# A change to a kernel

A Trainium2 kernel in raw Bass. Each change is traced through the code before it is run; then its result is given, and at the end why.

## The inputs

From the reference program:

~~~python
D_MODEL = 1024
BATCH = 1
SEQ = 256
DEPTH = 2
CTX_LEN = 256
GRID_W = 64
N_MOD = 9
D_FF = 2816
FFN_RES = 0.5
POOL_WIDTH = 256
POOL_WINDOWS = (2, 4, 8, 16)
POOL_GROUP = POOL_WIDTH // 4
DN_HEADS = 4
DN_DK = 64
DN_DV = 64
DN_CONV = 5
DN_CHUNK = 64
DN_QK = DN_HEADS * DN_DK
DN_VW = DN_HEADS * DN_DV
DN_CONV_CH = 2 * DN_QK + DN_VW
ATT_HEADS = 8
ATT_KV = 2
ATT_GROUP = ATT_HEADS // ATT_KV
ATT_HD = 64
ATT_BLOCK = 128
ROPE_BASE = 10000.0
N_BRANCH = 3
MIX_WIDTH = POOL_WIDTH + DN_VW + ATT_HEADS * ATT_HD
IN_SPLITS = (POOL_WIDTH, DN_CONV_CH, DN_VW, 4 * DN_HEADS,
             ATT_HEADS * ATT_HD, ATT_KV * ATT_HD, ATT_KV * ATT_HD, N_BRANCH * D_MODEL)
IN_COLS = POOL_WIDTH + DN_CONV_CH + DN_VW + 4 * DN_HEADS + ATT_HEADS * ATT_HD + 2 * ATT_KV * ATT_HD + N_BRANCH * D_MODEL
kernel_name = "hybrid_pool_deltanet_gqa_prefix_dit"
F32 = jnp.float32
_drawn_inputs = setup_inputs
def setup_inputs(seed: int = 0) -> dict:
    key = jax.random.key(seed)
    ks = iter(jax.random.split(key, 40))
    D = D_MODEL
    nrm = lambda shape, scale: jax.random.normal(next(ks), shape, F32) * scale
    gain = lambda shape: 1.0 + nrm(shape, 0.02)
    a_log = jnp.log(jax.random.uniform(next(ks), (DEPTH, 2, DN_HEADS), F32, 1.0, 16.0))
    dt = jnp.exp(jax.random.uniform(next(ks), (DEPTH, 2, DN_HEADS), F32, np.log(1e-3), np.log(1e-1)))
    dt_bias = dt + jnp.log(-jnp.expm1(-dt))
    w_branch = jnp.concatenate([nrm((DEPTH, POOL_WIDTH, D), POOL_WIDTH ** -0.5),
                                nrm((DEPTH, DN_VW, D), DN_VW ** -0.5),
                                nrm((DEPTH, ATT_HEADS * ATT_HD, D), (ATT_HEADS * ATT_HD) ** -0.5)], axis=1)
    return {
        "x": nrm((BATCH, SEQ, D), 1.0),
        "c": nrm((BATCH, D), 1.0),
        "ctx": nrm((BATCH, CTX_LEN, D), 1.0),
        "c_ctx": nrm((D,), 1.0),
        "w_ada": nrm((DEPTH, D, N_MOD * D), 0.5 * D ** -0.5),
        "b_ada": nrm((DEPTH, N_MOD * D), 0.02),
        "norm_ffn1": gain((DEPTH, D)),
        "w_ffn1_in": nrm((DEPTH, D, 2 * D_FF), D ** -0.5),
        "w_ffn1_out": nrm((DEPTH, D_FF, D), D_FF ** -0.5),
        "norm_mix": gain((DEPTH, D)),
        "w_in": nrm((DEPTH, D, IN_COLS), D ** -0.5),
        "pool_w": nrm((DEPTH, 4, POOL_GROUP, POOL_GROUP), POOL_GROUP ** -0.5),
        "pool_scale": gain((DEPTH, POOL_WIDTH)),
        "dn_conv": nrm((DEPTH, DN_CONV, DN_CONV_CH), DN_CONV ** -0.5),
        "dn_a_log": a_log,
        "dn_dt_bias": dt_bias,
        "dn_norm": gain((DEPTH, DN_DV)),
        "q_norm": gain((DEPTH, ATT_HD)),
        "k_norm": gain((DEPTH, ATT_HD)),
        "w_branch": w_branch,
        "w_out": nrm((DEPTH, D, D), D ** -0.5),
        "norm_ffn2": gain((DEPTH, D)),
        "w_ffn2_in": nrm((DEPTH, D, 2 * D_FF), D ** -0.5),
        "w_ffn2_out": nrm((DEPTH, D_FF, D), D_FF ** -0.5),
        "norm_final": gain((D,)),
    }
def setup_inputs(seed=0):
    import zlib
    import numpy as np
    out = dict(_drawn_inputs(seed))
    spreads = {}
    factors = {'norm_ffn1': 8.0,
     'norm_mix': 8.0,
     'pool_scale': 8.0,
     'dn_norm': 8.0,
     'q_norm': 8.0,
     'k_norm': 8.0,
     'norm_ffn2': 8.0,
     'norm_final': 2.794}
    for name, (base, spread) in spreads.items():
        noise = np.random.default_rng([zlib.crc32(name.encode()), seed]).standard_normal(out[name].shape)
        drawn = base * np.exp(spread * noise) if base else spread * noise
        out[name] = __import__('jax').numpy.asarray(drawn.astype(out[name].dtype))
    for name, factor in factors.items():
        out[name] = (out[name] * factor).astype(out[name].dtype)
    return out
~~~

## The kernel

This version passes the check below. Parts that the changes do not touch are left out, as marked.

~~~python
from contextlib import ExitStack
import numpy as np
import concourse.bass as bass
from concourse import mybir
F32 = mybir.dt.float32
F32R = mybir.dt.float32r
ACT = mybir.ActivationFunctionType
ALU = mybir.AluOpType
AXX = mybir.AxisListType.X
P = 128
D = 1024
KD = D // P
LAT, CTX = 256, 256
TOK = LAT + CTX
TT = TOK // P
# ... lines 16 to 21 left out
HD = 64
# ... lines 23 to 45 left out
assert 2 * sum(ADA_ROUNDS) == ADA_REST
V_ADA, V_N1, V_NM, V_N2, V_PS, V_CONV, V_DN, V_QN, V_KN = 0, 72, 80, 88, 96, 98, 128, 129, 130
N_VEC = 131
LEVELS = (16, 32, 64)
# ... lines 50 to 56 stand in the diff
SUM_POINTS, NORM_POINTS, LAST_POINTS = 3, 9, 2
LAST_UNITS = (4, 6)
Y_ORDER = (0, 1, 4, 5, 6, 7, 2, 3)
Y_EARLY = 6
# ... lines 61 to 76 stand in the diff
    if p < 0 or p + 1 >= len(gate_plan(l)):
        return range(0)
# ... lines 79 to 83 left out
def delta_point(l, w, i):
    return head_point(l, NAT[l]) + w * DELTA_POINTS + i
# ... lines 86 to 97 left out
def build_program(nc, a):
    with ExitStack() as ctx:
# ... lines 100 to 103 left out
        class Signal:
            def __init__(self, name, *per_layer):
                self.sem = sem(name)
                self.before = [sum(per_layer[:i]) for i in range(len(per_layer))]
            def at(self, layer, n):
                return self.before[layer] + n
# ... lines 110 to 118 left out
        ada = sb("ada", [P, 2, KD * P])
# ... lines 120 to 192 left out
        amT = sb("amT", [P, 16, P], at=s)
# ... lines 194 to 196 left out
        em = sb("em", [P, 2, 4, P], at=s)
        eg = sb("eg", [P, 2, 4, P], at=s)
        wT = sb("wT", [P, 2, TT, P], at=s)
# ... lines 200 to 203 left out
        beta = sb("beta", [P, TT, 8], at=s)
# ... lines 205 to 226 left out
        quads = [slice(q * QUAD, (q + 1) * QUAD) for q in range(P // QUAD)]
        def packed(h, q):
            r = quads[q]
            out = []
            for e in range(2):
                c = q * QUAD + e * SUB
                to = sub_pack[r, :].rearrange("p (i z t e) -> p e z t i", z=2, t=8, e=2)[:, e, :, 4 * h:4 * h + 4, :]
                old = amT[r, 4 * h:4 * h + 4, c:c + SUB].rearrange("p (o t) n -> p o t n", o=1)
                out.append((to, old.to_broadcast([QUAD, 2, 4, SUB]), minus_rows(e, r)))
            return out
        def sub_halves(r0, rows, c0, cols, row_step=SUB, col_step=1):
            return bass.AP(xm, 2 * P + r0 * SUB + c0, [[8 * P, P], [(SUB + 1) * SUB // 2, 2], [row_step, rows], [col_step, cols]])
        def sub_terms(at, left):
            if left:
                return bass.AP(xm, at, [[8 * P, P], [SUB, SUB // 2], [0, SUB // 2], [1, SUB // 2]])
            return bass.AP(xm, at, [[8 * P, P], [0, SUB // 2], [1, SUB // 2], [SUB, SUB // 2]])
        def turned_back(q, h):
            r = quads[q]
# ... lines 245 to 247 left out
        def t_mat(d, q):
            return tm[:, 8 * (1 - d) + q, :]
# ... lines 250 to 266 stand in the diff
        s_const = sem("const_loaded")
        s_gain = sem("final_gain_loaded")
# ... lines 269 to 345 left out
        bact = Signal("beta_ready", 1, 1)
# ... lines 347 to 356 left out
        nvr = Signal("never_rounded", 1, 1)
        nev = Signal("g_rows_masked", 8, 8)
# ... lines 359 to 365 stand in the diff
        gendx = Signal("g_end_exp", 1, 1)
        zro = Signal("t_zeroed", 2, 2)
# ... lines 368 to 372 left out
        amr = Signal("a_halves_ready", 4, 4)
# ... lines 374 to 434 left out
        def root_cols(l, i):
            return sum(2 * norm_tok(l, j) // P for j in range(9 if i >= 9 else 0, i))
        def conv_tok(l, j):
            return LAT if l and QKV_TILES[j] < 2 else TOK
        def decays(l, n):
            return n + 1 if l == 0 else n // 4 * 2 + min(n % 4, 1) + 1
        def outputs(l, w, t):
            return 4 * w + t + 1 if l == 0 else 2 * w + t - 1
        def n_lat(l):
            return (TT, LAT // P)[l]
        def spread_bank(i):
            return (0, 1, 4, 5)[i % 4]
# ... lines 447 to 453 stand in the diff
            return ((1, 3, 3), (4, 5, 5))[l][which]
        @block.sync
        def _(sp):
# ... lines 457 to 476 left out
            def mix(l):
                b0, no = MIX_BASE[l], (TOK, LAT)[l]
                def store(g):
                    sp.wait_ge(gev.sem, gev.at(l, g + 1))
                    sp.dma_start(gate_sums[l, g, :, 0:no], ada[:, g % 2, 0:no]).then_inc(s_gst[g % 2], 16)
                def gates(i):
                    for j in range(2):
                        sp.wait_ge(s_gst[j], 16 * (N_GATE // 2 * l + (3 * i + 4 - j) // 2))
                    if i >= 4:
                        sp.wait_ge(mg.sem, mg.at(l, i - 3))
                    sp.dma_start(gate_in[:, i % 4, :, 0:no],
                                 gate_sums[l, 3 * i:3 * i + 3, :, 0:no].rearrange("g p n -> p g n")
                                 ).then_inc(s_gld[i % 4], 16)
# ... lines 490 to 523 left out
        def _(pool):
# ... lines 525 to 528 left out
            def link(ins):
                chain[0] += 1
                ins.then_inc(s_pool, 1)
                pool.wait_ge(s_pool, chain[0])
# ... lines 533 to 561 left out
            def load_c(f):
                if f:
                    pool.wait_ge(*tile_ready(2, KD - 1))
                pool.dma_start(c_wide[:, :, :], a["c_rows"].rearrange("(o s) n -> o s n", o=1)
                               .to_broadcast([P, 2, D])).then_inc(s_wide, 16)
            def load_ada(r, wait=True):
                for j in range(2):
                    if wait:
                        pool.wait_ge(s_adu, 4 * r + 2 * j - 2)
                    pool.dma_start(ada[:, j, :], a["w_ada_t"][ADA_FIRST - KD + 2 * r + j]).then_inc(s_ada[j], 16)
            def mixer_pool(l):
                for w in range(2):
# ... lines 574 to 579 left out
                    if w:
                        pool.wait_ge(op.sem, op.at(l, outputs(l, 0, 3)))
                    for i in range(4 if l == 0 else 2):
                        pool.wait_ge(ega.sem, ega.at(l, decays(l, 4 * w + i)))
# ... lines 584 to 592 left out
                        ins.then_inc(qdd.sem, 1)
                        pool.wait_ge(qdd.sem, qdd.at(l, decays(l, 4 * w + i)))
# ... lines 595 to 604 left out
                    for t in range(3):
# ... lines 606 to 610 left out
                        pool.wait_ge(qdd.sem, qdd.at(l, decays(l, 4 * w + 3)))
# ... lines 612 to 642 left out
        def _(act):
            chain = [0]
            def link(ins):
                chain[0] += 1
                ins.then_inc(s_act, 1)
                act.wait_ge(s_act, chain[0])
# ... lines 649 to 666 left out
            def norm(s, l, which, n):
# ... lines 668 to 678 left out
                act.activation(rms[:, 0:n // P], ps[:, 6, 0:n // P], ACT.Sqrt, bias=eps_col[:, 0:1],
                               scale=1.0 / D).then_inc(s_rt, 1)
                if s == 0:
                    act.wait_ge(s_adad, 1)
                    act.activation(ada_rows[0:2, :, :], ps[0:2, 2:4, :], ACT.Copy).then_inc(s_adr, 1)
# ... lines 684 to 686 left out
                for k in range(KD):
                    act.wait_ge(s_t, KD * part(s) + k + 1)
                    if which == 3:
                        act.activation(out_t[:, k, :], buf_a[:, k % 2, 0:n], ACT.Identity,
                                       scale=nfin[:, k:k + 1]).then_inc(s_fin, 1)
# ... lines 692 to 694 left out
                    for i, cols in halves(n):
                        last = act.activation(buf_b[:, k % 2, cols], buf_a[:, k % 2, cols], ACT.Identity,
                                              bias=mod[:, l, 3 * which * KD + k, i:i + 1],
                                              scale=gain[:, l, which, k, i:i + 1])
                    link(last)
                    act.activation(h_hi[:, k, 0:n], buf_b[:, k % 2, 0:n], ACT.Copy).then_inc(s_hhi, 1)
                    if k == KD - 3 and s in FFN_STAGE:
                        casts(2, 4)
            def split_norm(s, l, which):
# ... lines 704 to 711 left out
                def root(p):
                    t = part_tiles(s, p, TOK)
                    act.wait_ge(s_sum, part(s, p) + 1)
                    act.activation(rms[:, t], ps[:, 6 + p, t], ACT.Sqrt, bias=eps_col[:, 0:1],
                                   scale=1.0 / D).then_inc(s_rt, 1)
                def shift(p, k):
# ... lines 718 to 721 left out
                    act.activation(norm_slot(k)[:, c], norm_slot(k)[:, c], ACT.Identity,
                                   bias=mod[:, l, 3 * which * KD + k, 1 - p:2 - p],
                                   scale=gain[:, l, which, k, 1 - p:2 - p]).then_inc(s_act, 1)
                def upper(p, k):
                    c = part_cols(s, p, TOK)
                    act.wait_ge(s_act, shifted[k])
                    act.activation(h_hi[:, k, c], norm_slot(k)[:, c], ACT.Copy).then_inc(s_hhi, 1)
# ... lines 729 to 751 left out
            def ffn(f):
                n = n_tok(f)
                b0, p0 = FFN_BASE[f], f * KF
                def finish(q, j):
# ... lines 756 to 758 left out
                    def upper():
                        act.wait_ge(s_mul, p0 + q + 1)
                        act.activation(a_hi[:, q, 0:n], buf_b[:, j, 0:n], ACT.Copy).then_inc(s_ahi, 1)
# ... lines 762 to 792 left out
            def mixer_act(l):
                b0, no = MIX_BASE[l], (TOK, LAT)[l]
                act.wait_ge(s_mixw, 16 * (l + 1))
                act.activation(ba_hi[:, :], ba_raw[:, :], ACT.Copy).then_inc(bah.sem, 1)
# ... lines 797 to 817 left out
                def take_tokens(n):
# ... lines 819 to 821 left out
                    act.activation(dst, ps[:, n - 5, 0:tok].rearrange("p (t n) -> p t n", n=P),
                                   ACT.Copy).then_inc(tke.sem, 1)
# ... lines 824 to 836 left out
                def roots(lo, hi):
# ... lines 838 to 843 left out
                    act.activation(rms[:, plain:end], ps[:, bank, plain:end], ACT.Sqrt, bias=eps_col[:, 0:1],
                                   scale=1.0 / HD).then_inc(hrt.sem, 1)
                def gate_sum(g):
                    act.wait_ge(s_pe, b0 + GATE_BLOCK + g + 1)
                    if l or g >= 2:
                        act.wait_ge(s_gst[g % 2], 16 * (N_GATE // 2 * l + g // 2))
                    act.activation(ada[:, g % 2, 0:no], ps[:, 6 + g % 2, 0:no], ACT.Copy).then_inc(gev.sem, 1)
                def gates(p):
                    for g in gates_finished(l, p):
                        gate_sum(g)
                        block(GATE_BLOCK + g + 3)
                def y_upper(j):
                    k = Y_ORDER[j]
                    act.activation(a_hi[:, KD + k, 0:no], y[:, k, 0:no], ACT.Copy).then_inc(yhi.sem, 1)
                for n in range(N_PROJ + 3):
# ... lines 859 to 862 left out
                    if n == 5:
                        act.wait_ge(bap.sem, bap.at(l, 1))
                        act.activation(ba_rowsT[0:16, :], ps[0:16, 6, :], ACT.Copy).then_inc(bat.sem, 1)
# ... lines 866 to 887 left out
                act.activation(beta[:, :, :], ba[:, :, 0:8], ACT.Sigmoid).then_inc(bact.sem, 1)
                act.wait_ge(s_bar, 16 * (l + 1))
                act.activation(neg_a[:, :], ba_rows[:, 8:16], ACT.Exp).then_inc(naa.sem, 1)
# ... lines 891 to 893 left out
                act.activation(ident_r, ident, ACT.Copy).then_inc(nvr.sem, 1)
# ... lines 895 to 900 left out
                for s in range(no // LAT):
                    act.wait_ge(pl1.sem, pl1.at(l, s + 1))
                    act.activation(pooled[:, s, :, :], ps[:, 4, :].rearrange("p (t n) -> p t n", t=2),
                                   ACT.Copy).then_inc(pl2.sem, 1)
# ... lines 905 to 912 left out
                for n in range(N + 1):
# ... lines 914 to 919 left out
                    if n >= 1:
# ... lines 921 to 924 left out
                        act.activation(probT[:, (n - 1) % 2, keys], ps[:, 2 + (n - 1) % 2, keys],
                                       ACT.Copy).then_inc(pte.sem, 1)
# ... lines 927 to 930 left out
                for j in range(4):
                    act.wait_ge(ntp.sem, ntp.at(l, j + 1))
                    dst = (k_nat, vd_nat)[j // 2]
                    act.activation(dst[:, :, (j % 2) * P:(j % 2 + 1) * P],
                                   ps[:, j % 2, :].rearrange("p (t n) -> p t n", t=TT), ACT.Copy).then_inc(nte.sem, 1)
                act.wait_ge(gct.sem, gct.at(l, 1))
                act.activation(g_exp[:, :, :, :], g_cum[:, :, :, :], ACT.Exp).then_inc(gex.sem, 1)
                act.wait_ge(gend.sem, gend.at(l, 1))
                act.activation(g_end[:, :, :, :], g_end[:, :, :, :], ACT.Exp)
                act.activation(g_state[:, :, :, :], g_state[:, :, :, :], ACT.Exp).then_inc(gendx.sem, 1)
                def decay_up(n):
                    i = n % 4
                    act.wait_ge(row.sem, row.at(l, n + 1))
                    if l == 0 or i < 2:
                        act.activation(decay_rows(i), ps[:, 2 + i % 2, :].rearrange("p (q n) -> p q n", q=4),
                                       ACT.Exp).then_inc(ega.sem, 1)
                def decay_mask(n):
# ... lines 948 to 972 stand in the diff
                    gates(delta_point(l, w, 1))
                    decay_up(4 * w + 3)
                    decay_mask(4 * w + 3)
                    ahead = gates_finished(l, delta_point(l, w, 2))
                    for g in ahead:
                        gate_sum(g)
                    pack(w, 0)
                    pack(w, 1)
                    for g in ahead:
                        block(GATE_BLOCK + g + 3)
                    gates(delta_point(l, w, 3))
                    late = gates_finished(l, delta_point(l, w, PREP_POINTS))
# ... lines 985 to 989 left out
                    for n in range(SPREAD, 2 * len(quads)):
                        to, back, half = turned_back(n // 2, n % 2)
                        last = act.activation(to, back, ACT.Copy, scale=half)
# ... lines 993 to 995 left out
                    for i in range(NL):
                        for h in range(2):
# ... lines 998 to 1000 left out
                            act.activation(um[:, 4 * h:4 * h + 4, :].rearrange("p q (i z c) -> p (q i) z c", z=2, c=b),
                                           solved_turned(b, h), ACT.Copy).then_inc(upd.sem, 1)
                        for g in late[-1:] if i == 0 else ():
                            block(GATE_BLOCK + g + 3)
                    for h in range(2):
                        for d in range(2):
                            act.wait_ge(fin.sem, fin.at(l, 4 * w + 2 * h + d + 1))
                            act.activation(u_mat(d)[:, 4 * h:4 * h + 4, :], t_bank(d, h), ACT.Copy).then_inc(uev.sem, 1)
                    for d in range(2):
                        act.wait_ge(wps.sem, wps.at(l, 2 * w + d + 1))
                        act.activation(wT[:, d, :, :], ps[:, 2 + d, :].rearrange("p (t n) -> p t n", t=TT),
                                       ACT.Copy).then_inc(wte.sem, 1)
                    for m in range(SCAN_POINTS):
# ... lines 1014 to 1019 stand in the diff
                gates(delta_point(l, 2, 0))
                roots(9, 11)
                gates(delta_point(l, 2, 1))
# ... lines 1023 to 1030 left out
                for i in range(KD):
# ... lines 1032 to 1035 left out
                    act.activation(a_hi[:, i, 0:no], buf_b[:, 0, 0:no], ACT.Copy).then_inc(mhi.sem, 1)
# ... lines 1037 to 1052 left out
        def _(vec):
            chain = [0]
            def link(ins):
                chain[0] += 1
                ins.then_inc(s_vec, 1)
                vec.wait_ge(s_vec, chain[0])
            def modulations(l, g0, g1):
                vec.wait_ge(s_const, 48)
                t0, t1 = g0 * KD, g1 * KD
# ... lines 1062 to 1086 left out
                vec.engine_nop().then_inc(s_mods, 1)
# ... lines 1088 to 1115 left out
            def split_norm(s):
# ... lines 1117 to 1122 left out
                def add(p, k):
# ... lines 1124 to 1149 left out
                def rest(p, k):
# ... lines 1151 to 1284 left out
            def mixer_vec(l):
# ... lines 1286 to 1291 left out
                def convolve(j):
# ... lines 1293 to 1297 left out
                    for i in range(TAPS):
# ... lines 1299 to 1305 left out
                        else:
                            vec.scalar_tensor_tensor(dst, src, w, dst, ALU.mult, ALU.add).then_inc(cnv.sem, 1)
                def gates(p):
                    for g in gates_finished(l, p - 1):
                        lower((g + 3) % RING, b0 + GATE_BLOCK + g + 3)
                for n in range(N_PROJ + 3):
                    if n >= RING:
                        lower(n % RING, b0 + n)
                    if n == 8:
# ... lines 1315 to 1319 left out
                        vec.tensor_tensor(gdt[:, :, :], ba[:, :, 8:16],
                                          ba_rows[:, 0:8].rearrange("p (o n) -> p o n", o=1)
                                          .to_broadcast([P, TT, 8]), ALU.add).then_inc(gab.sem, 1)
# ... lines 1323 to 1341 left out
                def rope(i):
# ... lines 1343 to 1349 left out
                    vec.tensor_tensor(dst, rms[:, 0:LAT], rms[:, LAT:TOK], ALU.add).then_inc(rop.sem, 1)
# ... lines 1351 to 1359 left out
                vec.wait_ge(bact.sem, bact.at(l, 1))
# ... lines 1361 to 1381 left out
                for n in range(N + 2):
# ... lines 1383 to 1395 left out
                        vec.tensor_copy(y[rows, 4 + t, cols], ps[rows, 4 + m % 2, 0:P]).then_inc(ate.sem, 1)
                    if n < N:
# ... lines 1398 to 1405 stand in the diff
                    sums = sub_sum.rearrange("p (i j) -> p i j", i=SUB)
                    t = sub_t.rearrange("p (i j) -> p i j", i=SUB)
                    link(vec.tensor_tensor(sums, raws[:, :, 0, :], raws[:, :, 1, :], ALU.add))
                    link(vec.tensor_scalar(sub_t, sub_sum, side_rows(1), None, ALU.mult))
                    link(vec.scalar_tensor_tensor(t, sub_sum.rearrange("p (i j) -> p j i", i=SUB), side_rows(0), t,
                                                  ALU.mult, ALU.add))
                    link(vec.tensor_tensor(sub_t, sub_t, low_mask, ALU.mult))
                    link(vec.tensor_copy(sub_t[:, 0:SUB * SUB:SUB + 1], ones[:, 0:SUB]))
                    gates(delta_point(l, w, PREP_POINTS - 1))
                    gates(delta_point(l, w, PREP_POINTS))
                    half = SUB // 2
                    for j in range(1, half - 1):
# ... lines 1418 to 1421 left out
                        link(vec.tensor_tensor(sub_halves(j + 1, rows, 0, j), sub_halves(j + 1, rows, 0, j), part, ALU.add))
# ... lines 1423 to 1426 left out
                    link(vec.tensor_reduce(made, terms, AXX, ALU.add))
# ... lines 1428 to 1434 left out
                    vec.engine_nop().then_inc(sbt.sem, 1)
                    vec.wait_ge(zro.sem, zro.at(l, w + 1))
                    for n in range(SPREAD):
# ... lines 1438 to 1441 left out
                vec.tensor_copy(g_cum[:, :, :, :], ps[:, 5, 0:2 * TT * 4].rearrange("p (d t h) -> p d t h", d=2, t=TT)
                                ).then_inc(gct.sem, 1)
                vec.wait_ge(gct.sem, gct.at(l, 1))
                totals = ps[:, 5, 32:64].rearrange("p (d t h) -> p d t h", d=2, t=TT)
                vec.tensor_scalar(g_minus[:, :, :, :], ps[:, 5, 0:2 * TT * 4].rearrange("p (d t h) -> p d t h", d=2, t=TT),
# ... lines 1447 to 1453 left out
                def scores_of(w, i):
                    d, h = i % 2, i // 2
                    cols = slice(2 * h * P, 2 * (h + 1) * P)
# ... lines 1457 to 1514 stand in the diff
                        for h in range(2):
# ... lines 1516 to 1518 left out
                        for h in range(2):
# ... lines 1520 to 1526 stand in the diff
                    for d in range(2):
                        vec.wait_ge(ups.sem, ups.at(l, 2 * w + d + 1))
# ... lines 1529 to 1535 stand in the diff
                        if t:
                            vec.wait_ge(ws.sem, ws.at(l, 3 * w + t))
                            for d in range(2):
                                tt = scan_tile(d, t)
                                for e in range(2):
                                    col = 4 * d + 2 * w + e
                                    last = vec.scalar_tensor_tensor(
                                        vnew[:, d, e, :], ps[:, 4 * e, d * HD:(d + 1) * HD],
                                        beta_minus[:, tt, col:col + 1], ub[:, 8 * d + 2 * tt + e, :],
                                        ALU.mult, ALU.add)
# ... lines 1546 to 1560 left out
                        if l == 0 or t >= 2:
                            vec.wait_ge(op.sem, op.at(l, outputs(l, w, t)))
# ... lines 1563 to 1571 left out
                            if t % 2 == 0:
                                vec.wait_ge(oe.sem, oe.at(l, outputs(l, w, t)))
# ... lines 1574 to 1592 left out
                for i in range(KD):
# ... lines 1594 to 1598 left out
                    vec.tensor_tensor(buf_b[:, 0, 0:no], rms[:, 0:no], g[:, 2], ALU.add).then_inc(mg.sem, 1)
# ... lines 1600 to 1633 left out
        def _(pe):
# ... lines 1635 to 1797 left out
            def mixer_pe(l):
# ... lines 1799 to 1833 left out
                def gates(p):
                    plan = gate_plan(l)
                    for c in range(plan[p], plan[p + 1]):
                        g, k = divmod(c, KD)
                        b = b0 + GATE_BLOCK + g
                        if k == 0:
                            pe.wait_ge(s_lo, b + 1)
                            if g >= 2:
                                pe.wait_ge(gev.sem, gev.at(l, g - 1))
                            else:
                                pe.wait_ge(bae.sem, bae.at(l, 1))
                        ins = products(ps[:, 6 + g % 2, 0:no], h_hi, h_lo, g, k, k, no, k == 0, k == KD - 1)
                        if k == KD - 1:
                            ins.then_inc(s_pe, 1)
# ... lines 1848 to 1941 left out
                for j in range(4):
# ... lines 1943 to 1945 left out
                    for t in range(TT):
# ... lines 1947 to 1949 left out
                for d in range(2):
                    ins = pe.matmul(ps[:, 5, d * TT * 4:(d + 1) * TT * 4], tri(d), gdt[:, :, 4 * d:4 * d + 4],
                                    start=True, stop=True)
                for d in range(2):
                    ins = pe.matmul(ps[:, 5, 32 + d * TT * 4:32 + (d + 1) * TT * 4], ones[:, :], gdt[:, :, 4 * d:4 * d + 4],
                                    start=True, stop=True)
                ins.then_inc(gcp.sem, 1)
# ... lines 1957 to 1963 stand in the diff
                        for q in range(4):
                            col = 4 * d + 2 * w + q % 2
                            ins = pe.matmul(ps[:, 2 + i % 2, q * P:(q + 1) * P],
# ... lines 1967 to 1981 stand in the diff
                        for q in range(4):
                            r = slice((q % 2) * HD, (q % 2 + 1) * HD)
                            cols = slice((t + q // 2) * P, (t + q // 2 + 1) * P)
                            ins = pe.matmul(ps[:, 4 + q % 2, cols], qkvT[r, 2 + w, cols], qkvT[r, 2 + w, cols],
                                            start=True, stop=True)
                            if l == 0 or t == 0:
# ... lines 1988 to 2002 stand in the diff
                    pe.wait_ge(low.sem, low.at(l, w + 1))
                    pe.wait_ge(lowa.sem, lowa.at(l, w + 1))
                    for i, b in enumerate(LEVELS):
# ... lines 2006 to 2011 stand in the diff
                            ins.then_inc(trp.sem, 1)
                            for q in range(4):
                                ins = pe.matmul(x_bank(h)[:, :, q, :].rearrange("p z (i c) -> p z i c", c=b),
                                                amT[:, 4 * h + q, :], t_old(b, 4 * h + q, 1), start=True, stop=True)
# ... lines 2016 to 2030 left out
                    for d in range(2):
# ... lines 2032 to 2038 stand in the diff
                    for d in range(2):
                        for q in range(8):
                            r = slice((q % 2) * HD, (q % 2 + 1) * HD)
                            ins = pe.matmul(ps[r, 2 + d, (q // 2) * P:(q // 2 + 1) * P], ke[:, 8 * d + q, :],
                                            u_mat(d)[:, q, :], start=True, stop=True)
                        ins.then_inc(wps.sem, 1)
                    pe.wait_ge(ube.sem, ube.at(l, 2 * w + 2))
                    pe.wait_ge(qdd.sem, qdd.at(l, decays(l, 4 * w + 3)))
                    def new_values(t, d, e):
                        return vnew[:, d, e, :] if t else ub[:, 8 * d + 2 * scan_tile(d, 0) + e, :]
                    for t in range(4):
                        if t:
                            pe.wait_ge(wte.sem, wte.at(l, 2 * w + 2))
                            pe.wait_ge(st.sem, st.at(l, 3 * w + t))
                            for d in range(2):
                                for e in range(2):
                                    r = slice(e * HD, (e + 1) * HD)
                                    ins = pe.matmul(ps[:, 4 * e, d * HD:(d + 1) * HD], wT[r, d, scan_tile(d, t), :],
# ... lines 2057 to 2062 stand in the diff
                            for d in range(2):
                                for e in range(2):
# ... lines 2065 to 2068 left out
                        if l == 0 or t >= 2:
                            if outputs(l, w, t) > 1:
                                pe.wait_ge(oe.sem, oe.at(l, outputs(l, w, t) - 1))
                            for d in range(2):
                                tt = scan_tile(d, t)
                                for e in range(2):
# ... lines 2075 to 2078 left out
                                                  start=True, stop=False)
                                    ins = pe.matmul(out, new_values(t, d, e), qkm[:, 8 * d + 2 * tt + e, :],
# ... lines 2081 to 2086 stand in the diff
                def branch(i, k0, k1):
                    bank = 3 * (i % 2) + (0 if k0 < 2 else 1 if k0 < 4 else 2)
# ... lines 2089 to 2091 left out
                gates(delta_point(l, 2, 0))
                for i in range(9, 11):
                    head_sum(i, no, 1)
                gates(delta_point(l, 2, 1))
# ... lines 2096 to 2211 left out
    proj, bas, gate, merge, outs, vec, pw, rows = [], [], [], [], [], [], [], []
# ... lines 2213 to 2251 left out
~~~

## The check

Each version is built for the chip and then run in the instruction-level simulator with its race detector on. The run must end, and the outputs must be finite and agree with the reference within bounds. A version can fail by a data race, a semaphore race, a deadlock, NaN or inf, wrong values, a read of memory that it has not written, or a refusal by the build. The simulator fills memory that was never written with NaN and refuses most reads of bytes that still belong to an earlier tile.

## Change 1, to the kernel above

~~~diff
--- before.py
+++ after.py
@@ -50,7 +50,7 @@
 SUB = LEVELS[0]
 QUAD = 2 * SUB
 PREP_UNITS = ((6, 6), (5, 6))
-SPREAD, PACKED = 5, 2
+SPREAD, PACKED = 5, (2, 3)
 NAT = (4 * QH, 2 * QH)
 N_GATE = 3 * KD
 GATE_BLOCK, BRANCH_BLOCK = N_PROJ, N_PROJ + N_GATE
@@ -61,16 +61,16 @@
 POOL_POINTS = (4, 2)
 QKV_TILES = (2, 3, 4, 5, 0, 1)
 PREP_POINTS = 4
-SCAN_UNITS = ((1, 2, 0, 2, 0, 2, 0), (2, 3, 2, 3, 0, 3, 0))
-SCAN_POINTS = len(SCAN_UNITS[0])
+SCAN_UNITS = (((1, 1, 0, 1, 0, 1, 0), (1, 2, 0, 2, 0, 2, 0)), ((2, 2, 1, 1, 0, 1, 0), (2, 3, 2, 3, 0, 3, 0)))
+SCAN_POINTS = len(SCAN_UNITS[0][0])
 DELTA_POINTS = PREP_POINTS + 1 + SCAN_POINTS
 NORM_ORDER = (4, 5, 6, 7, 8, 0, 1, 2, 3)
 def gate_plan(l):
     units = [KD] * SUM_POINTS + [2] * NORM_POINTS + [2] * POOL_POINTS[l] + [(1, 2)[l]] * NAT[l]
-    rest = N_GATE * KD - sum(units) - sum(LAST_UNITS) - 2 * sum(SCAN_UNITS[l])
+    rest = N_GATE * KD - sum(units) - sum(LAST_UNITS) - sum(map(sum, SCAN_UNITS[l]))
     for w in range(2):
         n = rest * (w + 1) // 2 - rest * w // 2
-        units += [PREP_UNITS[l][w]] * PREP_POINTS + [n - PREP_UNITS[l][w] * PREP_POINTS] + list(SCAN_UNITS[l])
+        units += [PREP_UNITS[l][w]] * PREP_POINTS + [n - PREP_UNITS[l][w] * PREP_POINTS] + list(SCAN_UNITS[l][w])
     units += LAST_UNITS
     return [sum(units[:i]) for i in range(len(units) + 1)]
 def gates_finished(l, p):
@@ -250,17 +250,17 @@
         def t_old(b, q, n):
             return bass.AP(tm, q * P + b, [[16 * P, P], [8 * P - b, 2], [2 * b, n * 64 // b], [1, b]])
         def t_bank(d, h):
-            return ps[:, 3 - d + 2 * h, :].rearrange("p (q n) -> p q n", q=4)
+            return ps[:, 3 - d - 2 * h, :].rearrange("p (q n) -> p q n", q=4)
         def solved_turned(b, h):
-            return bass.AP(ps, (2 + 2 * h) * TOK, [[8 * TOK, P], [2 * b, 4 * 64 // b], [TOK + b, 2], [1, b]])
+            return bass.AP(ps, (2 - 2 * h) * TOK, [[8 * TOK, P], [2 * b, 4 * 64 // b], [TOK + b, 2], [1, b]])
         def x_bank(h):
-            return ps[:, h, :].rearrange("p (z q n) -> p z q n", z=2, q=4)
+            return ps[:, 4 + h, :].rearrange("p (z q n) -> p z q n", z=2, q=4)
         def x_half(h):
             return xm[:, 8 * h:8 * h + 8, :].rearrange("p (z q) n -> p z q n", z=2)
         def u_mat(d):
             return um[:, 8 * d:8 * d + 8, :]
-        eg_late = wT[:, :, :, :]
-        ub = em[:, :, :, :].rearrange("p a q (b n) -> p (a q b) n", b=2)
+        em_late = amT[:, 8:16, :].rearrange("p (a q) n -> p a q n", a=2)
+        ub = amT[:, 8:16, :].rearrange("p q (b n) -> p (q b) n", b=2)
         kd = eg[:, :, :, :].rearrange("p a q n -> p a (q n)")[:, :, 0:4 * HD].rearrange("p a (q n) -> p a q n", q=4)
         ps = ctx.enter_context(nc.psum_tensor("ps", [P, 8, 512], F32))
         mod_ps = ps[:, 7, 0:2 * DEPTH * ADA].rearrange("p (t s) -> p t s", s=2)
@@ -359,7 +359,8 @@
         gng = Signal("g_minus_ready", 1, 1)
         ega = Signal("eg_ready", 8, 4)
         eax = Signal("e_ready", 8, 8)
-        edn = Signal("e_used", 8, 8)
+        qkd = Signal("decayed_scores_ready", 2, 2)
+        ams = Signal("a_first_direction_ready", 4, 4)
         qdd = Signal("q_decayed", 8, 4)
         gram = Signal("grams_ready", 4, 4)
         gend = Signal("g_end_ready", 1, 1)
@@ -447,7 +448,11 @@
         def channel_rows(n):
             return (prob[:, 0, :], probT[:, 0, :], probT[:, 1, :])[n - 7]
         def decay_rows(i):
-            return (eg, eg_late)[i // 2][:, i % 2, :, :]
+            if i < 2:
+                return ada[:, i, TOK:2 * TOK].rearrange("p (q n) -> p q n", q=4)
+            return eg[:, i - 2, :, :]
+        def masked_decays(i):
+            return (em, em_late)[i // 2][:, i % 2, :, :]
         def scan_tile(d, t):
             return ((2, 3, 0, 1), (3, 2, 1, 0))[d][t]
         def mods_at(l, which):
@@ -948,25 +953,33 @@
                     w, i = divmod(n, 4)
                     d, t0 = i % 2, 2 * (i // 2)
                     act.wait_ge(nev.sem, nev.at(l, n + 1))
-                    if i >= 2:
-                        act.wait_ge(edn.sem, edn.at(l, n - 1))
+                    if w and i == 0:
+                        act.wait_ge(qkd.sem, qkd.at(l, 1))
                     for q in range(4):
                         col = 2 * w + q % 2
-                        last = act.activation(em[:, i % 2, q, :], ps[:, 2 + i % 2, q * P:(q + 1) * P], ACT.Exp,
+                        last = act.activation(masked_decays(i)[:, q, :], ps[:, 2 + i % 2, q * P:(q + 1) * P], ACT.Exp,
                                               bias=g_minus[:, d, t0 + q // 2, col:col + 1])
                     last.then_inc(eax.sem, 1)
+                    if d == 0:
+                        act.wait_ge(eax.sem, eax.at(l, n + 1))
+                        for q in range(4):
+                            col = 2 * w + q % 2
+                            last = act.activation(amT[:, 2 * i + q, :], masked_decays(i)[:, q, :], ACT.Copy,
+                                                  scale=beta[:, t0 + q // 2, col:col + 1])
+                        last.then_inc(ams.sem, 1)
                 def pack(w, h):
                     act.wait_ge(amr.sem, amr.at(l, 2 * w + h + 1))
-                    for q in range(PACKED, len(quads)):
+                    for q in range(PACKED[h], len(quads)):
                         for to, old, minus in packed(h, q):
                             last = act.activation(to, old, ACT.Copy, scale=minus)
                     last.then_inc(cmp.sem, 1)
                 act.wait_ge(gng.sem, gng.at(l, 1))
                 for w in range(2):
-                    decay_up(4 * w)
-                    decay_up(4 * w + 1)
-                    decay_mask(4 * w)
-                    decay_mask(4 * w + 1)
+                    if w == 0:
+                        decay_up(0)
+                        decay_up(1)
+                        decay_mask(0)
+                        decay_mask(1)
                     gates(delta_point(l, w, 0))
                     decay_up(4 * w + 2)
                     decay_mask(4 * w + 2)
@@ -1014,6 +1027,13 @@
                         gates(delta_point(l, w, PREP_POINTS + 1 + m))
                         if w and m < Y_EARLY:
                             y_upper(m)
+                        if w == 0 and m == 1:
+                            act.wait_ge(qdd.sem, qdd.at(l, decays(l, 1)))
+                            decay_up(4)
+                        if w == 0 and m == 3:
+                            decay_up(5)
+                        if w == 0 and m in (4, 5):
+                            decay_mask(m)
                 act.wait_ge(oe.sem, oe.at(l, outputs(l, 1, 3)))
                 for i in range(9, 11):
                     square(i, 9)
@@ -1398,8 +1418,6 @@
                         gates(head_point(l, n))
                 def sub_blocks(w):
                     pack(w, 1)
-                    if l == 0:
-                        scores_of(w, 3).then_inc(edn.sem, 1)
                     vec.wait_ge(cmp.sem, cmp.at(l, 2 * w + 2))
                     link(vec.transpose(sub_raw, sub_pack))
                     raws = sub_raw.rearrange("p (i h j) -> p i h j", i=SUB, h=2)
@@ -1457,58 +1475,46 @@
                     return vec.tensor_tensor(
                         qkm[:, 8 * d + 4 * h:8 * d + 4 * h + 4, :].rearrange("p (t e) n -> p t e n", e=2),
                         ps[:, 0:2, cols].rearrange("p e (t n) -> p t e n", t=2),
-                        em[:, i % 2, :, :].rearrange("p (t e) n -> p t e n", e=2), ALU.mult)
+                        masked_decays(i).rearrange("p (t e) n -> p t e n", e=2), ALU.mult)
                 def pack(w, h):
                     vec.wait_ge(amr.sem, amr.at(l, 2 * w + h + 1))
-                    for q in range(PACKED):
+                    for q in range(PACKED[h]):
                         for to, old, minus in packed(h, q):
                             last = vec.tensor_scalar(to, old, minus, None, ALU.mult)
                     link(last)
-                def decayed_grams(w, i):
-                    d, h = i % 2, i // 2
+                def decayed_grams(w, h):
                     t0 = 2 * h
                     a_half = amT[:, 4 * h:4 * h + 4, :].rearrange("p (t e) n -> p t e n", e=2)
-                    bt = beta[:, t0:t0 + 2, 4 * d + 2 * w:4 * d + 2 * w + 2]
-                    if d == 0:
-                        last = vec.tensor_tensor(
-                            a_half, em[:, d, :, :].rearrange("p (t e) n -> p t e n", e=2),
-                            bt.rearrange("p t (e o) -> p t e o", o=1).to_broadcast([P, 2, 2, P]), ALU.mult)
-                    else:
-                        vec.wait_ge(edn.sem, edn.at(l, 4 * w + i))
-                        for q in range(4):
-                            last = vec.scalar_tensor_tensor(amT[:, 4 * h + q, :], em[:, d, q, :],
-                                                            bt[:, q // 2, q % 2:q % 2 + 1], amT[:, 4 * h + q, :],
-                                                            ALU.mult, ALU.add)
-                        link(last)
-                        last = vec.tensor_tensor(a_half, a_half,
-                                                 ps[:, 4:6, t0 * P:(t0 + 2) * P].rearrange("p e (t n) -> p t e n", t=2),
-                                                 ALU.mult)
-                        last.then_inc(amr.sem, 1)
-                    if l == 0 and i == 3:
-                        return
-                    if l == 0 or i < 2:
-                        last = scores_of(w, i)
-                    elif d:
-                        last = vec.engine_nop()
-                    last.then_inc(edn.sem, 1)
+                    vec.wait_ge(ams.sem, ams.at(l, 2 * w + h + 1))
+                    vec.wait_ge(eax.sem, eax.at(l, 4 * w + 2 * h + 2))
+                    for q in range(4):
+                        col = 4 + 2 * w + q % 2
+                        last = vec.scalar_tensor_tensor(amT[:, 4 * h + q, :], masked_decays(2 * h + 1)[:, q, :],
+                                                        beta[:, t0 + q // 2, col:col + 1], amT[:, 4 * h + q, :],
+                                                        ALU.mult, ALU.add)
+                    link(last)
+                    vec.wait_ge(gram.sem, gram.at(l, 2 * w + h + 1))
+                    vec.tensor_tensor(a_half, a_half,
+                                      ps[:, 4:6, t0 * P:(t0 + 2) * P].rearrange("p e (t n) -> p t e n", t=2),
+                                      ALU.mult).then_inc(amr.sem, 1)
                 def y_lower(j):
                     k = Y_ORDER[j]
                     vec.wait_ge(yhi.sem, yhi.at(l, j + 1))
                     vec.tensor_tensor(a_lo[:, KD + k, 0:no], y[:, k, 0:no], a_hi[:, KD + k, 0:no].bitcast(F32),
                                       ALU.subtract).then_inc(ylo.sem, 1)
                 for w in range(2):
-                    if w:
-                        vec.wait_ge(op.sem, op.at(l, outputs(l, 0, 3)))
-                    for i in range(4):
-                        vec.wait_ge(eax.sem, eax.at(l, 4 * w + i + 1))
-                        vec.wait_ge(gram.sem, gram.at(l, 2 * w + i // 2 + 1))
-                        vec.wait_ge(bact.sem, bact.at(l, 1))
-                        decayed_grams(w, i)
-                        if i == 1:
-                            pack(w, 0)
-                        if i < PREP_POINTS - 1:
-                            gates(delta_point(l, w, i))
+                    vec.wait_ge(bact.sem, bact.at(l, 1))
+                    decayed_grams(w, 0)
+                    pack(w, 0)
+                    gates(delta_point(l, w, 0))
+                    gates(delta_point(l, w, 1))
+                    decayed_grams(w, 1)
+                    gates(delta_point(l, w, 2))
                     sub_blocks(w)
+                    vec.wait_ge(gram.sem, gram.at(l, 2 * w + 2))
+                    for i in range(4 if l == 0 else 2):
+                        last = scores_of(w, i)
+                    last.then_inc(qkd.sem, 1)
                     late = [GATE_BLOCK + g + 3 for g in gates_finished(l, delta_point(l, w, PREP_POINTS))]
                     assert len(late) <= 3
                     for i, b in enumerate(LEVELS):
@@ -1520,7 +1526,7 @@
                             n = 2 * NL * w + 2 * i + h
                             vec.wait_ge(yps.sem, yps.at(l, n + 1))
                             t = t_old(b, 4 * h, 4)
-                            v = ps[:, h, :].rearrange("p (z x c) -> p z x c", z=2, c=b)
+                            v = ps[:, 4 + h, :].rearrange("p (z x c) -> p z x c", z=2, c=b)
                             vec.tensor_tensor(t, t, v, ALU.subtract).then_inc(tup.sem, 1)
                         for n in late[i:i + 1]:
                             lower(n % RING, b0 + n)
@@ -1529,7 +1535,7 @@
                         bt = beta[:, :, 4 * d + 2 * w:4 * d + 2 * w + 2]
                         vec.tensor_tensor(
                             ub[:, 8 * d:8 * d + 8, :].rearrange("p (t e) n -> p t e n", e=2),
-                            ps[:, d, :].rearrange("p (t e n) -> p t e n", t=TT, e=2),
+                            ps[:, 4 + d, :].rearrange("p (t e n) -> p t e n", t=TT, e=2),
                             bt.rearrange("p t (e o) -> p t e o", o=1).to_broadcast([P, TT, 2, HD]),
                             ALU.mult).then_inc(ube.sem, 1)
                     for t in range(4):
@@ -1957,7 +1963,7 @@
                 pe.wait_ge(nte.sem, nte.at(l, 4))
                 pe.wait_ge(gct.sem, gct.at(l, 1))
                 for w in range(2):
-                    def decay_rows_of(i):
+                    def decay_rows_of(w, i):
                         n, d, t0 = 4 * w + i, i % 2, 2 * (i // 2)
                         if n >= 2:
                             pe.wait_ge(eax.sem, eax.at(l, n - 1))
@@ -1967,15 +1973,15 @@
                                             gdt[:, t0 + q // 2, col:col + 1].to_broadcast([P, P]), tri(d),
                                             start=q == 0, stop=True, skip_group_check=q > 0)
                         ins.then_inc(row.sem, 1)
-                    def never(i):
+                    def never(w, i):
                         n, d = 4 * w + i, i % 2
                         if l == 0 or i < 2:
                             pe.wait_ge(ega.sem, ega.at(l, decays(l, n)))
                         pe.matmul(ps[:, 2 + i % 2, :].rearrange("p (q n) -> p q n", q=4), ident_r, mask_never(d), start=False, stop=True,
                                   skip_group_check=True).then_inc(nev.sem, 1)
-                    decay_rows_of(0)
-                    decay_rows_of(1)
                     if w == 0:
+                        decay_rows_of(0, 0)
+                        decay_rows_of(0, 1)
                         pe.wait_ge(nvr.sem, nvr.at(l, 1))
                         pe.wait_ge(gend.sem, gend.at(l, 1))
                     for t in (0, 2):
@@ -1988,15 +1994,16 @@
                                 ins = pe.matmul(ps[:, q % 2, cols], qkvT[r, 2 + w, cols], qkvT[r, w, cols],
                                                 start=True, stop=True)
                         ins.then_inc(gram.sem, 1)
-                    never(0)
-                    never(1)
+                    if w == 0:
+                        never(0, 0)
+                        never(0, 1)
                     gates(delta_point(l, w, 0))
-                    decay_rows_of(2)
+                    decay_rows_of(w, 2)
                     gates(delta_point(l, w, 1))
-                    never(2)
-                    decay_rows_of(3)
+                    never(w, 2)
+                    decay_rows_of(w, 3)
                     gates(delta_point(l, w, 2))
-                    never(3)
+                    never(w, 3)
                     gates(delta_point(l, w, 3))
                     gates(delta_point(l, w, PREP_POINTS))
                     pe.wait_ge(eax.sem, eax.at(l, 4 * w + 4))
@@ -2006,6 +2013,8 @@
                         for h in range(2):
                             if i:
                                 pe.wait_ge(tup.sem, tup.at(l, 2 * NL * w + 2 * (i - 1) + h + 1))
+                            if i == 0 and h:
+                                pe.wait_ge(qkd.sem, qkd.at(l, w + 1))
                             for d in range(2):
                                 for q in range(4):
                                     ins = pe.transpose(t_bank(d, h)[:, q, :], t_mat(d, 4 * h + q), ident)
@@ -2032,7 +2041,7 @@
                         pe.wait_ge(uev.sem, uev.at(l, 4 * w + 3 + d))
                         for q in range(8):
                             h = 2 * w + q % 2
-                            ins = pe.matmul(ps[:, d, q * HD:(q + 1) * HD], u_mat(d)[:, q, :],
+                            ins = pe.matmul(ps[:, 4 + d, q * HD:(q + 1) * HD], u_mat(d)[:, q, :],
                                             vd_nat[:, q // 2, h * HD:(h + 1) * HD], start=True, stop=True)
                         ins.then_inc(ups.sem, 1)
                     pe.wait_ge(keg.sem, keg.at(l, w + 1))
@@ -2057,6 +2066,8 @@
                                                     state[r, t % 2, d, :], start=True, stop=True)
                             ins.then_inc(ws.sem, 1)
                             gates(delta_point(l, w, PREP_POINTS + 2 * t))
+                            if w == 0:
+                                (decay_rows_of, decay_rows_of, never)[t - 1](1, (0, 1, 1)[t - 1])
                             pe.wait_ge(vn.sem, vn.at(l, 3 * w + t))
                         if t < 3:
                             pe.wait_ge(kds.sem, kds.at(l, 3 * w + t + 1))
@@ -2081,6 +2092,8 @@
                                                     start=(t == 0), stop=True)
                             ins.then_inc(op.sem, 1)
                         gates(delta_point(l, w, PREP_POINTS + 1 + 2 * t))
+                        if w == 0 and t == 2:
+                            never(1, 0)
                     if w == 0:
                         pe.wait_ge(oe.sem, oe.at(l, outputs(l, 0, 3)))
                 bm = b0 + BRANCH_BLOCK
~~~

### Trace

1. Hunks in diff order.
 - `PACKED` becomes `(2, 3)`, one per half. `SCAN_UNITS` becomes per layer and per `w`, and `gate_plan` follows.
 - `t_bank` goes to bank 3-d-2h, `solved_turned` to bank 2-2h, `x_bank` to 4+h.
 - `eg_late` is dropped. `em_late` and `ub` both use `amT[:, 8:16]`.
 - `edn` goes; `qkd` (2 per layer) and `ams` (4 per layer) arrive.
 - `decay_rows(0/1)` go to `ada[:, i, 512:1024]`, and 2/3 to `eg`.
 - ACT: `decay_mask` also writes the scaled first direction into `amT`. The `w`=1 `decay_up(4)`, `decay_up(5)`, `decay_mask(4)` and `decay_mask(5)` move into the `w`=0 scan.
 - Vector: `decayed_grams` works per half. All `scores_of` calls move after `sub_blocks`. Subtractions read bank 4+h, and `ub` is built from bank 4+d.
 - PE: `decay_rows_of(w, i)` and `never(w, i)` are hoisted into the scan, and `qkd` is awaited before the second half of level 0.

2. Shapes. `ada` is [P, 2, 1024], so the upper half holds 4x128 columns. `gate_sum` writes `0:no` with `no` at most 512, so the two are disjoint. `amT[:, 8:16]` viewed `(a q)` with a=2 gives [P,2,4,128]; viewed `(q b)` it gives 16x64. Both fit.

3. Is `em_late` read after `ub` overwrites it? `scores_of(w, 2..3)` runs on Vector before `qkd`. The `ub` write follows a wait on `ups`, whose PE matmuls come after PE's `qkd` wait. In `w`=1, `decay_mask(6)` waits `nev` 7, issued by PE after all its `vn` waits and `oe` of `w`=0. The order is carried.

4. Does `decay_mask(4)` overwrite live `em`? It waits `qkd.at(l, 1)`, which comes after every score of `w`=0. It also writes `amT[:, 0:4]`; ACT has already waited `fin`, after the level products. `decay_mask(5)` follows on the same queue. Closed.

5. Does `decay_up(4)` overwrite rows that Pool still reads? It waits `qdd` at `decays(l, 1)` = 2 in both layers, which covers rows 0 and 1. Closed. `kd` shares `eg`, and Pool waits `qdd` for 4w+3 in its `kd` part. In `w`=1, `decay_up(6)` waits a row that PE writes only after the first scan.

6. Banks. With h=1, `t_bank` is now bank 1 or 0, which held the scores. PE waits `qkd.at(l, w + 1)` at i=0, h=1, so the scores have been read. `x_bank` is bank 4 or 5, where the grams were read before `amr`; `low` follows on Vector. Hoisted rows use banks 2 and 3, which ACT emptied before `wte`; PE waits `wte` at t>=1. The scan's state and output banks are in lines left out.

7. Hoisted handshake, `w`=0. PE at t=1 raises `row` 5, and ACT at m=1 raises `ega` 5 (l=0) or 3 (l=1). PE at t=2 raises `row` 6 and ends with `never(1,0)`; ACT m=3 and m=4 follow. PE at t=3 does `never(1,1)`, and ACT m=5 follows. `decay_rows_of(1,0)` needs `eax` 3 and `decay_rows_of(1,1)` needs `eax` 4, both done in prep. No cycle is found there.

8. The gate plan. The line defining `QH` is left out. One attention step covers one head and 128 queries, so 8 heads give NAT = (32, 16). The body of `gates_finished` is partly left out; gates whose eighth chunk falls inside the point are taken.
 Layer 0: 24+18+8+32 = 82. Scans are 4 and 7, rest = 192-82-10-11 = 89, split 44 and 45. `w`=0: 82, prep 106, late point to 126, scan 130. `w`=1: prep 154, late point to 175, scan 182, last 192. The sum agrees.
 Layer 1: 24+18+4+32 = 78. Scans are 7 and 13, rest = 192-78-10-20 = 84, split 42 and 42. `w`=0: prep 98, late point +22 to 120, scan 127. `w`=1: prep +24 to 151, late point +18 to 169, scan 182, last 192.

9. Does `assert len(late) <= 3` hold? Layer 0: 106 to 126 finishes gates 13 and 14; 154 to 175 finishes 19 and 20. Layer 1: 98 to 120 finishes 12, 13, 14; 151 to 169 finishes 18, 19, 20. The maximum is 3, so it holds.

10. Can PE start every gate chunk of the late point? PE at k==0 does `pe.wait_ge(s_lo, b + 1)`. Vector lowers blocks for gates 0..2 in `range(N_PROJ + 3)`, then block g+3 once g is finished, through `gates(p)` on `gates_finished(l, p - 1)`. Gates finished at point PREP_POINTS itself are served by `late`, and `late[i:i+1]` is lowered only after the level-i `vec.wait_ge(yps.sem, ...)`. With g0 the first gate unfinished at that point's start, PE may therefore start at most g0+2 there.
 - l=0, `w`=0: 106, g0=13; the last chunk, 125, is gate 15 = g0+2. Good.
 - l=0, `w`=1: 154, g0=19; chunk 174 is gate 21 = g0+2. Good.
 - l=1, `w`=0: 98, g0=12; chunk 119 is gate 14. Good, with the boundary exact.
 - l=1, `w`=1: 151, g0=18, since chunk 151 is gate 18 k=7. The last chunk, 168, is gate 21, k=0 = g0+3. Its wait needs block 21 lowered, and that is `late[0]`.

11. Following the cycle. PE sits in `gates(delta_point(1, 1, PREP_POINTS))` at chunk 168, waiting for `s_lo` of gate 21. The level loop producing `yps` stands after that call on the same in-order PE stream. Vector finished `gates(delta_point(l, w, PREP_POINTS))` (up to gate 17, so block 20), the scores and `qkd`, and waits for the first `xps` of `w`=1, made in the same PE level loop ahead of `yps`. Block 21 comes only after that wait. Neither can move.

12. Did the old plan have this? Old layer 1: rest = 192-78-10-26 = 78, split 39 and 39. `w`=0: 98 to 117, g0=12, last gate 14. `w`=1: 130, prep 154, late point to 169; g0=19, and chunk 168 is gate 21 = g0+2. It was available, so the old counts agree with a passing kernel. The smaller first scan moved the start from 154 to 151, leaving gate 18 unfinished.

13. If `QH` were 4, layer 1 would give 62, rest 100, late point 82 to 112: four finished gates against the assert of 3, a build stop. The 8-head reading is the supported one.

14. Weighing. The buffer and bank moves close on printed waits except for the unseen scan banks. The gate plan yields a PE/Vector cycle in layer 1, `w`=1, on every schedule, resting on the inferred head count. A deadlock is forecast.

Verdict before the run: it deadlocks (chance of passing: 14 in 100).

### Result

The version failed with a data race.

~~~text
PsumBankConflict: PSUM bank conflict (core 0): DVE READ(ps) and the earlier PE WRITE(ps) both use PSUM bank 4, partitions 0-31, and nothing orders them: the earlier instruction is PE instruction #3244 and engine DVE is only synchronized with PE instructions through #3239.
Prior Instruction I-9690 :  PE Matmult out=[dt.float32@ps_set+2432:[[4096, 128], [1, 128]]] in=[dt.float32@qkvT_set+1920:[[3072, 64], [1, 128]], dt.float32@qkvT_set+1920:[[3072, 64], [1, 128]]] start_tensor_calc=True stop_tensor_calc=True tile_size=(64, 128) tile_position=(0, 0) 
Current Instruction I-4683 : DVE TensorTensor wait:S[grams_ready]>=3 out=[dt.float32@amT_set:[[2048, 128], [1, 512]]] in=[dt.float32@amT_set:[[2048, 128], [1, 512]], dt.float32@ps_set+2048:[[4096, 128], [128, 2], [512, 2], [1, 128]]] op=AluOpType.mult  update:S[a_halves_ready]++1
~~~

## Trying a fix

PE's matmul I-9690 writes bank 4, columns 384:512, the `t`=2 gram. DVE's I-4683 waits `grams_ready` 3, layer 0, `w`=1, `h`=0, and reads columns 0:256 of banks 4 and 5. That count covers only `t`=0. Previously `eax` followed `never`, issued after both groups; hoisting `never(1, 0)` and `never(1, 1)` removed that cover. The read must wait `2 * w + 2`, since the conflict is by bank.

Steps 10 and 11 name a second fault, likely through `QH` = 8: layer 1's late point spans 151 to 169, so PE waits for block 21 while its lowering needs `yps`. Gate 18 must finish before that point. Seven units per prep point give 155 to 169, leave the new scan units alone, and let `gates(delta_point(l, w, PREP_POINTS))` lower block 21.

~~~diff
--- before.py
+++ after.py
@@ -50,5 +50,5 @@
 SUB = LEVELS[0]
 QUAD = 2 * SUB
-PREP_UNITS = ((6, 6), (5, 6))
+PREP_UNITS = ((6, 6), (5, 7))
 SPREAD, PACKED = 5, (2, 3)
 NAT = (4 * QH, 2 * QH)
@@ -1494,5 +1494,5 @@
                                                         ALU.mult, ALU.add)
                     link(last)
-                    vec.wait_ge(gram.sem, gram.at(l, 2 * w + h + 1))
+                    vec.wait_ge(gram.sem, gram.at(l, 2 * w + 2))
                     vec.tensor_tensor(a_half, a_half,
                                       ps[:, 4:6, t0 * P:(t0 + 2) * P].rearrange("p e (t n) -> p t e n", t=2),
~~~

PE issues both gram groups before any gate of that pass, so the later count adds no cycle and orders every gram write before the read. The prep bounds become 127, 134, 141, 148, 155; chunk 144 needs block 18, lowered before `decayed_grams(w, 1)`. The late point finishes only gates 19 and 20, and the plan still ends at 192. Left-out scan banks, the inferred `QH` and layer 1, not yet reached, remain the risks; a pass is likelier. Chance of passing: 75 in 100.

The patched version passed the check.

The run confirms that the race is gone and nothing follows it; the patched version was not run on a chip. The wait cures the race and restores an order that the kernel had before the change, in which the first half's read also came after the `t`=2 grams. The `PREP_UNITS` hunk moves four chunks out of the late point; it rests on the left-out `QH`, and no run tested it alone. "Gate 18 must finish before that point" is too strong: ending the point at 168 also avoids gate 21.

## Why change 1 failed

Two engines may not be in one PSUM bank and quadrant at once, even at disjoint columns: that is the Trainium skill's PSUM page. Before the change, `eax` gave cover through `never(1, 0)` and `never(1, 1)`. On a chip an overlap raises `PSUM_COLLISION` and the reader mostly gets wrong data, so harm is possible there (not run). For the gate plan, PE may start only blocks whose lowering does not wait for its own later work.

The trace in hindsight. Step 6 closed banks 4 and 5 with "where the grams were read before `amr`". It checked only what follows the gram read and took for granted that the read follows all gram writes. Step 7 followed the hoisted handshake only for cycles, and never asked what the moved `never` had ordered. Step 14's claim that the moves close on printed waits does not hold.

The counts in steps 8 to 12 recompute. Their deadlock in layer 1, given NAT 16 there, is likely real but was never seen in a run: the race in layer 0 stopped the first run, and the patched version changes the plan as well. Step 14 ranked this later fault first.

To carry over. When a PE handshake is hoisted ahead of other PE work, list every consumer that relied on it to cover that work, and check that some wait, its own or one reached through a chain, still orders its read against every PE write to the same bank and quadrants that could be in flight, other columns included.
